# A change to a kernel

A Trainium2 kernel in raw Bass. Each change is traced through the code before it is run; then its result is given, and at the end why.

## The inputs

From the reference program:

~~~python
D_MODEL = 1024
BATCH = 1
SEQ = 256
DEPTH = 2
HEAD_DIM = 64
GROUP_HEADS = 4
GROUP_WIDTH = GROUP_HEADS * HEAD_DIM
N_GROUPS = 4
MIX_WIDTH = N_GROUPS * GROUP_WIDTH
ROPE_THETA = 10000.0
EPS = 1e-6
Q_BLOCK = 128
NEG = -1e30
MLA_Q_RANK = 192
MLA_KV_RANK = 128
MLA_NOPE = 64
MLA_ROPE = 32
MLA_V = 64
MLA_QK = MLA_NOPE + MLA_ROPE
SWA_KV_HEADS = 2
WINDOW = 128
MOBA_BLOCK = 256
MOBA_TOPK = 3
D_FF = 2816
CONV_WIDTH = 3
PLE_DIM = 256
SB_COLS = 3 * GROUP_WIDTH
MLA_COLS = MLA_Q_RANK + MLA_KV_RANK + MLA_ROPE
SWA_COLS = GROUP_WIDTH + 2 * SWA_KV_HEADS * HEAD_DIM
MOBA_COLS = 3 * GROUP_WIDTH
OFF_SB = 0
OFF_MLA = OFF_SB + SB_COLS
OFF_SWA = OFF_MLA + MLA_COLS
OFF_MOBA = OFF_SWA + SWA_COLS
N_IN = OFF_MOBA + MOBA_COLS
kernel_name = 'hybrid_parallel_head_groups_block'
_drawn_inputs = setup_inputs
def setup_inputs(seed: int = 0) -> dict:
    key = jax.random.key(seed)
    ks = jax.random.split(key, 32)
    f32 = jnp.float32
    def nrm(k, shape, fan_in):
        return jax.random.normal(k, shape, f32) * (fan_in ** -0.5)
    def gain(k, shape):
        return 1.0 + 0.05 * jax.random.normal(k, shape, f32)
    L = DEPTH
    return {
        'x': jax.random.normal(ks[0], (BATCH, SEQ, D_MODEL), f32),
        'p': jax.random.normal(ks[1], (DEPTH, BATCH, SEQ, PLE_DIM), f32),
        'positions': jnp.tile(jnp.arange(SEQ, dtype=jnp.int32)[None, :], (BATCH, 1)),
        'attn_norm': gain(ks[2], (L, D_MODEL)),
        'w_in': nrm(ks[3], (L, D_MODEL, N_IN), D_MODEL),
        'mla_q_norm': gain(ks[4], (L, MLA_Q_RANK)),
        'mla_w_uq': nrm(ks[5], (L, MLA_Q_RANK, GROUP_HEADS * MLA_QK), MLA_Q_RANK),
        'mla_kv_norm': gain(ks[6], (L, MLA_KV_RANK)),
        'mla_w_ukv': nrm(ks[7], (L, MLA_KV_RANK, GROUP_HEADS * (MLA_NOPE + MLA_V)), MLA_KV_RANK),
        'mla_q_gain': gain(ks[8], (L, MLA_QK)),
        'mla_k_gain': gain(ks[9], (L, MLA_QK)),
        'swa_q_gain': gain(ks[10], (L, HEAD_DIM)),
        'swa_k_gain': gain(ks[11], (L, HEAD_DIM)),
        'swa_sinks': 0.5 * jax.random.normal(ks[12], (L, GROUP_HEADS), f32),
        'moba_q_gain': gain(ks[13], (L, HEAD_DIM)),
        'moba_k_gain': gain(ks[14], (L, HEAD_DIM)),
        'group_norm': gain(ks[15], (L, MIX_WIDTH)),
        'w_o': nrm(ks[16], (L, MIX_WIDTH, D_MODEL), MIX_WIDTH * 2 * DEPTH),
        'ffn_norm': gain(ks[17], (L, D_MODEL)),
        'w_up': nrm(ks[18], (L, D_MODEL, 2 * D_FF), D_MODEL),
        'conv_w': nrm(ks[19], (L, CONV_WIDTH, 2 * D_FF), CONV_WIDTH),
        'conv_b': 0.01 * jax.random.normal(ks[20], (L, 2 * D_FF), f32),
        'w_down': nrm(ks[21], (L, D_FF, D_MODEL), D_FF * 2 * DEPTH),
        'ple_proj': nrm(ks[22], (L, PLE_DIM, D_MODEL), PLE_DIM * 2 * DEPTH),
        'ple_gate': nrm(ks[23], (L, D_MODEL, D_MODEL), D_MODEL),
    }
def setup_inputs(seed=0):
    import zlib
    import numpy as np
    out = dict(_drawn_inputs(seed))
    spreads = {}
    factors = {'mla_q_norm': 4.667,
     'mla_q_gain': 4.278,
     'mla_k_gain': 4.526,
     'swa_q_gain': 4.066,
     'swa_k_gain': 4.485,
     'swa_sinks': 64.0,
     'moba_q_gain': 4.8,
     'moba_k_gain': 4.567,
     'conv_b': 8.0}
    for name, (base, spread) in spreads.items():
        noise = np.random.default_rng([zlib.crc32(name.encode()), seed]).standard_normal(out[name].shape)
        drawn = base * np.exp(spread * noise) if base else spread * noise
        out[name] = __import__('jax').numpy.asarray(drawn.astype(out[name].dtype))
    for name, factor in factors.items():
        out[name] = (out[name] * factor).astype(out[name].dtype)
    return out
~~~

## The kernel

This version passes the check below. Parts that the changes do not touch are left out, as marked.

~~~python
from contextlib import ExitStack
import numpy as np
import concourse.bass as bass
from concourse import mybir
F32 = mybir.dt.float32
F32R = mybir.dt.float32r
BF16 = mybir.dt.bfloat16
I32 = mybir.dt.int32
ALU = mybir.AluOpType
ACT = mybir.ActivationFunctionType
AX = mybir.AxisListType
P = 128
D = 1024
SEQ = 256
DEPTH = 2
TT = SEQ // P
KT = D // P
H = 4
HD = 64
GW = H * HD
# ... lines 21 to 24 left out
NOPE, PE_DIM = 64, 32
QK = NOPE + PE_DIM
# ... lines 27 to 31 left out
OFF_MOBA = OFF_SWA + GW + 2 * 2 * HD
# ... lines 33 to 36 left out
S_MLAQ, S_MLAK = 256, 256 + QK
S_QN = S_MLAK + QK
# ... lines 39 to 77 left out
_at = [0]
def _cols(n):
    _at[0] += n
    return _at[0] - n
ST_X = _cols(8)
ST_L = _cols(8)
ST_PE = _cols(2)
ST_M = _cols(32)
ST_B = _cols(32)
ST_S = _cols(24)
RS_MLA, RS_MOBA, RS_SWA = _cols(8), _cols(8), _cols(8)
MX = _cols(8)
NB = _cols(8)
SNK = _cols(8)
DENS = [_cols(8) for _ in range(3)]
RDEN = _cols(8)
ST_G = _cols(16)
ST_ALL = _at[0]
GROUP_ORDER = [SB, MLA, MOBA, SWA]
PER_LAYER = {
    "x_squared": 8, "roots": 12, "hn_ready": 4, "xT_ready": 12, "hT_ready": 4, "diag_made": 1, "row_root": 1,
    "xT_high": 12, "xT_low": 12, "pr_ready": 6, "squared": 7, "sums_ready": 4, "ssk_ready": 1,
# ... lines 100 to 106 stand in the diff
    "wo_done": 3, "x_mid": 4, "low_copied": 2 * STEPS, "halves_summed": 2 * STEPS, "tap2": 4 * STEPS, "tap1": 4 * STEPS, "conv_done": 4 * STEPS,
    "silu": STEPS, "prod": STEPS, "g_high": STEPS, "g_low": STEPS,
    "proj_done": 3, "pp_ready": 4, "down_done": 3, "x_mlp": 4, "gate_ready": 3, "sigmoid": 4, "ple_term": 4,
    "x_done": 4, "tables": 1, "sg_landed": 16, "uq_landed": 16, "uq2_landed": 16,
    "ukv_landed": 16, "conv_landed": 16, "p_landed": 16, "ng_landed": 16,
}
PAIRED = (0, 2, 1, 3)
GROUPED = (0, 1, 2, 3)
EVEN_ODD = ((slice(0, HD), slice(0, H, 2)), (slice(HD, P), slice(1, H, 2)))
LOW_HIGH = ((slice(0, HD), slice(0, 2)), (slice(HD, P), slice(2, H)))
PART_BANKS = (5, 4, 6)
PART_COLS = (slice(512, 1024), slice(0, 512), slice(1024, 1536))
PARTS = 3
AT_START, AT_MIDDLE, AT_GATE = (4, 5, 6, 7), (0, 1, 2, 3), (4, 5, 6, 7)
PROJ_BANKS = (4, 6, 5, 7)
def part_heads(order, part):
    if part == 1:
        return slice(0, H)
    heads = order[part:part + 2]
    return slice(H + heads[0], H + heads[1] + 1, heads[1] - heads[0])
def build(nc, x_in, p_cols, positions, w_in, w_uq, w_ukv, attn_cols, norm_gains,
          small_gains, w_o, w_up, conv_cols, w_down, ple_proj, ple_gate, out):
    with ExitStack() as ctx:
# ... lines 130 to 141 left out
        hT = sb("hT", [P, KT, SEQ])
        hT_hl = sb("hT_hl", [P, KT * 2 * SEQ + UP_AT], F32R)
        sb("hT_edge", [P, 256 - UP_AT])
        gT_h = sb("gT_h", [P, 2, 2, SEQ], F32R)
        gT_l = sb("gT_l", [P, 2, 2, SEQ], F32R)
        with nc.sbuf_tensor("pT_l", [P, 2, SEQ], F32R) as pT_l:
            pass
        pT = sb("pT", [P, 2, SEQ])
        pT_h = sb("pT_h", [P, 2, SEQ], F32R)
        ng = sb("ng", [P, 2 * D])
        gcol = sb("gcol", [P, DEPTH, KT])
        rrow = sb("rrow", [P, SEQ])
        sg = sb("sg", [P, S_ROW])
        with nc.sbuf_tensor("uq_l", [P, 2, H * QK], F32R) as uq_l:
            pass
        uq = sb("uq", [P, 2, H * QK])
        with nc.sbuf_tensor("ukv_l", [P, H * 2 * HD], F32R) as ukv_l:
            pass
        ukv = sb("ukv", [P, H * 2 * HD])
        ukv_h = sb("ukv_h", [P, H * 2 * HD], F32R)
        conv = sb("conv", [P, 4, 2 * FT])
        ident = sb("ident", [P, P])
        ident_b = sb("ident_b", [P, P], BF16)
        causal = sb("causal", [P, P], BF16)
        above = sb("above", [P, P], BF16)
# ... lines 167 to 170 left out
        inv_freq = sb("inv_freq", [P, HD // 2])
        pos_i = sb("pos_i", [P, TT], I32)
        pos_f = sb("pos_f", [P, TT])
        rope_c = sb("rope_c", [P, TT, HD])
        rope_s = sb("rope_s", [P, TT, HD])
        rope_c32 = sb("rope_c32", [P, TT, PE_DIM])
        rope_s32 = sb("rope_s32", [P, TT, PE_DIM])
        gc = sb("gc", [P, 4, TT, HD])
        gs = sb("gs", [P, 4, TT, HD])
        pr = sb("pr", [P, 2, TT, 512])
        kpe = sb("kpe", [P, TT, PE_DIM])
        with nc.sbuf_tensor("g_late", [P, 2, STEPS - EARLY, 2, SEQ], F32R) as g_late:
# ... lines 183 to 185 left out
        mT = sb("mT", [P, 2, H, SEQ])
        v_moba = sb("v_moba", [P, TT, GW])
        v_swa = sb("v_swa", [P, TT, 2 * HD])
        v_sb = sb("v_sb", [P, TT, GW])
        rot = sb("rot", [P, TT, 512])
        uq_h = sb("uq_h", [P, 2, H * QK], F32R)
        tmp = sb("tmp", [P, 1024])
        qk_moba = sb("qk_moba", [P, H + 2, SEQ])
        qk_swa = sb("qk_swa", [P, H + 1, SEQ])
        qk_sb = sb("qk_sb", [P, H + 2, SEQ])
# ... lines 196 to 203 left out
        ps = ctx.enter_context(nc.psum_tensor("ps", [P, 8, 512], F32))
        mk = hT[:].rearrange("p k n -> p (k n)")[:, 0:TT * H * QK].rearrange(
# ... lines 206 to 216 left out
        hT_all, hU_all = (hT_hl[:, a:a + KT * 2 * SEQ].rearrange("p (k a n) -> p k a n", k=KT, a=2)
# ... lines 218 to 229 left out
        low_halves = [a[:, H:H + 2, :] for a in (qk_sb, qk_moba)]
# ... lines 231 to 245 left out
        F = {name: sem(name) for name in PER_LAYER}
# ... lines 247 to 256 left out
        def quarter(i):
            t, half = divmod(i, 2)
            return t, slice(half * 512, (half + 1) * 512)
# ... lines 260 to 273 left out
        def _(sp):
            for t in range(TT):
                sp.dma_start(x[:, t, :], x_in[0, t * P:(t + 1) * P, :]).then_inc(x_landed[t], 16)
            for layer in range(DEPTH):
# ... lines 278 to 284 left out
                def rows(w, k, n):
# ... lines 286 to 290 left out
                for u, (c, w, k, n) in enumerate(WIN_PARTS):
                    load(rows(w_in, k, n)[:, :, c:c + w], u)
                    if layer == 0 and u == M_SB_K:
                        load_small(sp, 0)
                for n, (k, m) in enumerate(WO_ROWS):
                    load(rows(w_o, k, m), U_WO + n)
                load(rows(ple_proj, 0, 2), U_PROJ)
# ... lines 298 to 302 left out
                for s in range(STEPS):
                    load(rows(w_down, 2 * s, 2), U_DOWN + s)
                for n, (k, m) in enumerate(GATE_ROWS):
                    load(rows(ple_gate, k, m), U_GATE + n)
# ... lines 307 to 312 left out
        def _(pool):
            for t, v in ((neg_half, -0.5), (ident, 0.0), (causal, 0.0), (above, 0.0),
                         (neg_tri, -1.0), (neg_ones, -1.0)):
                pool.memset(t[:], v).then_inc(consts_made, 1)
            for j in range(HD // 2):
                freq = float(np.float32(ROPE_THETA ** (-2.0 * j / HD)))
# ... lines 319 to 321 left out
            for t, op, fill, sign in ((ident, ALU.not_equal, 1.0, 1), (causal, ALU.is_ge, NEG, 1),
                                      (above, ALU.is_gt, NEG, -1), (neg_tri, ALU.is_ge, 0.0, 1)):
# ... lines 324 to 327 left out
            pool.tensor_copy(ident_b[:], ident[:]).then_inc(consts_made, 1)
# ... lines 329 to 339 left out
            for layer in range(DEPTH):
# ... lines 341 to 362 left out
                def heads_root(a, kh, rs, n):
                    m = TT * (H + kh)
                    pool.wait_ge(F["sums_ready"], base["sums_ready"] + n)
                    chained(mean(a, m, HD))
                    chained(inverse_root(a, m))
                    r = stat(a + m, m).rearrange("p (t h) -> p t h", t=TT)
                    query_scale(rs, r[:, :, 0:H], HD)
                if layer == 0:
                    pool.memset(uq[QR - P:P, 1, :], 0.0).then_inc(consts_made, 1)
                    pool.wait_ge(consts_made, 13)
                    for z in (qk_sb, qk_moba, qk_swa):
# ... lines 374 to 381 left out
                def make_tables():
                    for i, c in enumerate((S_SWAQ, S_SWAK, S_MOBAQ, S_MOBAK)):
                        def gain(a, n):
                            return sg[:, a:a + n].unsqueeze(1).broadcast_to([P, TT, n])
                        for o, table, g in (
                                (gc[:, i], rope_c[:], gain(c, HD)),
# ... lines 388 to 403 left out
                chained(mean(ST_M, 16, QK))
                chained(inverse_root(ST_M, 16))
                query_scale(RS_MLA, stat(ST_M + 16, 8).rearrange("p (t h) -> p t h", t=TT), QK)
# ... lines 407 to 419 left out
        def _(act):
# ... lines 421 to 425 left out
            for layer in range(DEPTH):
# ... lines 427 to 441 left out
                def x_high(n, banks, quarters=range(4)):
                    for k in quarters:
                        t, half = divmod(k, 2)
                        c = slice(4 * half, 4 * half + 4), slice(t * P, (t + 1) * P)
# ... lines 446 to 466 left out
                def exps(g, rs, den, order=PAIRED, parts=range(PARTS)):
# ... lines 468 to 471 left out
                    for part in parts:
                        act.wait_ge(F["softmax_bias"], base["softmax_bias"] + PARTS * g + part + 1)
                        cols = range(ST_ALL)[part_heads(order, part)]
                        w = PART_COLS[part]
                        w = (w.stop - w.start) // len(cols)
                        for i, col in enumerate(cols):
# ... lines 478 to 547 left out
                for t in range(TT):
                    copied(mq[:, t].rearrange("p h n -> p (h n)"), ps[:, 4 + 2 * t, 0:H * QK],
# ... lines 550 to 553 left out
                act.activation(rot[:, :, 0:H * QK], mq.rearrange("p t h n -> p t (h n)"),
# ... lines 555 to 563 left out
                for b in range(3):
                    c = slice(b * 512, (b + 1) * 512)
                    act.wait_ge(F["sb_z"], base["sb_z"] + b + 1)
                    act.activation(sb_e[:, c], ps[:, 4 + b, :], ACT.Abs).then_inc(F["sb_abs"], 1)
                for b in range(3):
                    c = slice(b * 512, (b + 1) * 512)
# ... lines 570 to 572 left out
                for b in range(3):
                    c = slice(b * 512, (b + 1) * 512)
# ... lines 575 to 582 left out
                def mT_out(t):
                    for a in range(2):
                        copied(mT[0:QK, a, :, t * P:(t + 1) * P],
                               ps[0:QK, a, :].rearrange("p (k n) -> p k n", k=H),
# ... lines 587 to 596 left out
                for b in range(3):
                    c = slice(b * 512, (b + 1) * 512)
# ... lines 599 to 613 left out
                for t in range(TT):
                    for rows, heads in EVEN_ODD:
                        copied(qk_moba[rows, heads, t * P:(t + 1) * P],
                               ps[rows, t, 0:256].rearrange("p (k n) -> p k n", k=2),
                               "moba_T", 1 + t, "mobaT_ready")
                    copied(qk_moba[:, H:H + 2, t * P:(t + 1) * P],
# ... lines 620 to 625 left out
                for t in range(TT):
                    for rows, heads in LOW_HIGH:
                        copied(qk_swa[rows, heads, t * P:(t + 1) * P],
                               ps[rows, 2 + t, 0:256].rearrange("p (k n) -> p k n", k=2),
                               "swa_T", 1 + t, "swaT_ready")
                    copied(qk_swa[:, H, t * P:(t + 1) * P], ps[:, 2 + t, 256:384],
# ... lines 632 to 643 left out
                exps(2, RS_SWA, DENS[2], GROUPED)
                act.wait_ge(F["sink_arg"], base["sink_arg"] + PARTS)
# ... lines 646 to 664 left out
                def low_half(s, half):
                    bank = 4 * (1 - s % 2) + 2 * half
                    unit_done(act, layer, unit_up(s, half))
                    act.activation(low_halves[half], ps[:, bank:bank + 2, SEQ:2 * SEQ], ACT.Copy
                                   ).then_inc(F["low_copied"], 1)
                def taps(s, half):
                    par, bank = s % 2, 4 * (1 - s % 2) + 2 * half
                    act.wait_ge(F["halves_summed"], base["halves_summed"] + 2 * s + half + 1)
                    for j in range(2):
                        f = s * 2 + half * FT + j
                        act.activation(cv[par][:, 2 * half + j, :], ps[:, bank + j, 0:SEQ],
# ... lines 676 to 723 left out
        def _(pe):
            pe.sem_inc(w_used, RING)
            pe.wait_ge(consts_made, 12)
            for layer in range(DEPTH):
# ... lines 728 to 737 left out
                def split_product(dst, a_h, a_l, b_h, b_l, start, stop):
                    pe.matmul(dst, a_h, b_h, start=start, stop=False, skip_group_check=True)
                    pe.matmul(dst, a_h, b_l, start=False, stop=False, skip_group_check=True)
                    return pe.matmul(dst, a_l, b_h, start=False, stop=stop,
                                     skip_group_check=True)
                def project_tile(u, t, banks, col, quarters=None, part=None):
                    (slot, high), (_, w, k0, n) = unit(u), WIN_PARTS[u]
                    if quarters is not None:
                        pe.wait_ge(F["hT_ready"], base["hT_ready"] + 2 * t + quarters + 1)
                    for i in part or range(n):
                        k, c, tok = k0 + i, slice(i * w, (i + 1) * w), slice(t * P, (t + 1) * P)
                        o = ps[:, banks[t], col:col + w]
                        if u in WHOLE:
                            mm = pe.matmul(o, hT[:, k, tok], raw[:, slot, c], start=k == 0,
                                           stop=k == KT - 1, skip_group_check=True)
# ... lines 753 to 761 left out
                def project_T(u, bank, columns=range(2), blocks=range(KT), halves=False):
                    slot, high = (u % DEEP, w_high(u)) if halves else unit(u)
                    for j in columns:
                        for k in blocks:
                            c = slice(k * 256 + j * P, k * 256 + (j + 1) * P)
                            mm = split_product(ps[:, bank, j * 256:(j + 1) * 256],
# ... lines 768 to 774 left out
                        if ready:
                            pe.wait_ge(F[ready[0]], base[ready[0]] + ready[1] + k + 1)
                        elif layer:
                            pe.wait_ge(F["x_done"], 4 * (layer - 1) + k + 1)
                        else:
                            pe.wait_ge(x_landed[t], 16)
                        for j in range(4):
                            c = (4 * half + j) * P
                            mm = pe.transpose(ps[:, banks[k], j * P:(j + 1) * P],
                                              src[:, t, c:c + P], ident[:])
                        mm.then_inc(F["xT_ready"], 1)
                def wide(u, n, k0, act_h, act_l, first, last, name=None):
                    slot, high = unit(u)
                    for b in range(4):
                        t, half = divmod(b, 2)
                        tok = slice(t * P, (t + 1) * P)
                        for k in range(n):
                            c = slice(k * D + half * 512, k * D + half * 512 + 512)
                            mm = split_product(ps[:, b, :],
                                               act_h[:, k0 + k, tok], act_l[:, k0 + k, tok],
                                               high[:, c], wl[:, slot, c],
                                               first and k == 0, last and k == n - 1)
# ... lines 797 to 803 stand in the diff
                            pe.matmul(o, q(h)[:, 0:P], k(h)[:, 0:P], start=(h == 0), stop=False,
                                      skip_group_check=True)
                            mm = pe.matmul(o, ident_b[:], causal[:], start=False, stop=True,
                                           skip_group_check=True)
                        return mm
                    def tile_1(heads, bank):
                        for i, h in enumerate(heads):
# ... lines 811 to 826 stand in the diff
                        for j in range(4):
                            c = PART_COLS[part].start + j * P
                            mm = pe.transpose(ps[:, PART_BANKS[part], j * P:(j + 1) * P],
                                              pb[:, c:c + P], ident[:])
                        mm.then_inc(F["probs_T"], 1)
                def pv(g, v, bank, order=PAIRED):
                    for part in range(PARTS):
                        pe.wait_ge(F["pt_ready"], base["pt_ready"] + PARTS * g + part + 1)
                        if part == 1:
                            for h in range(H):
                                pe.matmul(ps[:, bank, h * HD:(h + 1) * HD],
                                          pt[:, h * P:(h + 1) * P], v(h, 0), start=True,
                                          stop=True, skip_group_check=True)
                            continue
                        for i, h in enumerate(order[part:part + 2]):
                            for k in range(TT):
                                c = PART_COLS[part].start + i * 256 + k * P
                                mm = pe.matmul(ps[:, bank, 256 + h * HD:256 + (h + 1) * HD],
                                               pt[:, c:c + P], v(h, k), start=(k == 0),
                                               stop=(k == TT - 1), skip_group_check=True)
                    mm.then_inc(F["pv_ready"], 1)
                def latent_B(t, lows):
                    tok = slice(t * P, (t + 1) * P)
# ... lines 850 to 852 left out
                    for i in range(KT // 2):
                        k, c = KT // 2 + i, slice(i * MLA_COLS, (i + 1) * MLA_COLS)
                        o = ps[:, t, 0:MLA_COLS]
                        if lows:
                            mm = pe.matmul(o, hT_l[:, k, tok], pt_r[:, c], start=False,
                                           stop=k == KT - 1, skip_group_check=True)
                        else:
                            pe.matmul(o, hT_h[:, k, tok], pt_r[:, c], start=False, stop=False,
                                      skip_group_check=True)
                            pe.matmul(o, hT_h[:, k, tok], wl[:, M_MLA_B, c], start=False,
                                      stop=False, skip_group_check=True)
# ... lines 864 to 886 left out
                pe.matmul(ps[:, 7, 256:512], neg_ones[:], tmp[:, 768:1024], start=True,
                          stop=True, skip_group_check=True).then_inc(F["row_root"], 1)
                project_T(M_SB_K, 3, columns=(0,))
                for t in range(TT):
                    pe.wait_ge(F["lat_done"], base["lat_done"] + t + 1)
                    for n, (c, w) in enumerate(((0, P), (P, QR - P), (QR, KVR))):
                        mm = pe.transpose(ps[0:w, 4 + t, n * P:(n + 1) * P], pr[:, 0, t, c:c + w],
                                          ident[:])
                    mm.then_inc(F["lat_T"], 1)
                project_T(M_SB_K, 3, columns=(1,))
                if layer == 0:
                    pe.wait_ge(consts_made, 16)
                pe.wait_ge(F["up_low"], base["up_low"] + 2)
                pe.wait_ge(F["cT_low"], base["cT_low"] + 2)
                pe.wait_ge(F["rrow_ready"], base["rrow_ready"] + 1)
                for t in range(TT):
                    tok = slice(t * P, (t + 1) * P)
                    o = ps[:, 4 + 2 * t, 0:H * QK]
                    for k in range(2):
                        split_product(o, cT_h[:, k, tok], cT_l[:, k, tok], uq_h[:, k, :],
                                      uq_l[:, k, :], k == 0, k == 1)
                    split_product(ps[:, 5 + 2 * t, :], cT_h[:, 2, tok], cT_l[:, 2, tok],
                                  ukv_h[:], ukv_l[:], True, True).then_inc(F["mla_up"], 1)
                pe.wait_ge(F["pr_ready"], base["pr_ready"] + 2)
                project(M_SB_V, (0, 1), 0)
                pe.wait_ge(F["sbT_ready"], base["sbT_ready"] + 3)
                project(M_MOBA_A, (2, 3), 0)
# ... lines 914 to 933 stand in the diff
                        for h in range(H):
                            mm = pe.transpose(ps[0:QK, a, h * P:(h + 1) * P], src[:, t, h, :],
                                              ident[:])
                    mm.then_inc(F["mla_T"], 1)
                pe.wait_ge(F["v_ready"], base["v_ready"] + 2)
                pe.wait_ge(F["mla_qk"], base["mla_qk"] + 2)
                mla_T(0)
                project_tile(M_SWA_A, 0, SWA_BANKS, 0)
                pe.wait_ge(F["pr_ready"], base["pr_ready"] + 3)
                project_tile(M_SWA_A, 1, SWA_BANKS, 0)
                pe.wait_ge(F["mT_ready"], base["mT_ready"] + 2)
                mla_T(1)
                pe.wait_ge(signs_made, 2)
                pe.wait_ge(F["sp_low"], base["sp_low"] + 3)
                for b in range(2):
                    for j in range(2):
                        i = 2 * b + j
                        h = PAIRED[i]
                        o = ps[:, 4 + b, j * 256:(j + 1) * 256]
                        pe.matmul(o, neg_tri_r[:], sp_h[b][:, j * 256:(j + 1) * 256],
                                  start=False, stop=False, skip_group_check=True)
                        pe.matmul(o, neg_tri_r[:], pt_r[:, i * 256:(i + 1) * 256],
                                  start=False, stop=False, skip_group_check=True)
                        pe.matmul(o[:, P:256], neg_ones_r[:], sp_h[2][:, h * P:(h + 1) * P],
                                  start=False, stop=False, skip_group_check=True)
                        mm = pe.matmul(o[:, P:256], neg_ones_r[:],
                                       pt_r[:, 1024 + h * P:1024 + (h + 1) * P], start=False,
                                       stop=True, skip_group_check=True)
                    mm.then_inc(F["sb_minus"], 1)
                pe.matmul(ps[:, 6, :], neg_tri_r[:], sp_h[2], start=False, stop=False,
                          skip_group_check=True)
                pe.matmul(ps[:, 6, :], neg_tri_r[:], pt_r[:, 1024:1536], start=False, stop=True,
                          skip_group_check=True).then_inc(F["sb_minus"], 1)
# ... lines 967 to 969 left out
                for t in range(TT):
                    for h in range(H):
                        o = ps[:, 3, t * 256 + h * HD:t * 256 + (h + 1) * HD]
                        c = PAIRED.index(h) * 256 + t * P
                        mm = pe.matmul(o, sb_e[:, c:c + P], v_sb[:, 0, h * HD:(h + 1) * HD],
                                       start=True, stop=(t == 0), skip_group_check=True)
                        if t == 1:
                            mm = pe.matmul(o, sb_e[:, 1024 + h * P:1024 + (h + 1) * P],
                                           v_sb[:, 1, h * HD:(h + 1) * HD], start=False,
                                           stop=True, skip_group_check=True)
# ... lines 980 to 989 left out
                def project_out(n, banks=range(4)):
# ... lines 991 to 994 left out
                    for b in banks:
                        t, half = divmod(b, 2)
                        cols = [slice(k * D + half * 512, k * D + half * 512 + 512)
                                for k in range(m)]
                        tok = slice(t * P, (t + 1) * P)
                        if last and b == 0:
                            for k, c in enumerate(cols):
                                pe.matmul(ps[:, b, :], act_h[:, k0 % 2 + k, tok], high[:, c],
                                          start=False, stop=False, skip_group_check=True)
                                pe.matmul(ps[:, b, :], act_h[:, k0 % 2 + k, tok], wl[:, slot, c],
                                          start=False, stop=False, skip_group_check=True)
                            pe.wait_ge(F["mix_low"], base["mix_low"] + 4)
                            for k, c in enumerate(cols):
                                mm = pe.matmul(ps[:, b, :], act_l[:, k0 % 2 + k, tok], high[:, c],
                                               start=False, stop=k == m - 1,
                                               skip_group_check=True)
                        else:
                            for k, c in enumerate(cols):
                                mm = split_product(ps[:, b, :], act_h[:, k0 % 2 + k, tok],
                                                   act_l[:, k0 % 2 + k, tok], high[:, c],
                                                   wl[:, slot, c], n == 0 and k == 0,
                                                   last and k == m - 1)
                        if last and b < 3:
                            mm.then_inc(F["wo_done"], 1)
# ... lines 1019 to 1025 stand in the diff
                        mm = pe.transpose(ps[:, t, j * P:(j + 1) * P], rot[:, t, j * P:(j + 1) * P],
                                          ident[:])
                    mm.then_inc(F["moba_T"], 1)
                pe.wait_ge(F["pr_ready"], base["pr_ready"] + 6)
                pe.wait_ge(F["v_ready"], base["v_ready"] + 4)
                project_tile(M_MOBA_V, 0, (2, 3), 0)
                group_T(0)
                project_tile(M_MOBA_V, 1, (2, 3), 0, part=range(0, 4))
                probs_T(0)
                project_tile(M_MOBA_V, 1, (2, 3), 0, part=range(4, KT))
                pe.wait_ge(F["mix_low"], base["mix_low"] + 1)
                pv(0, lambda h, k: mkv[:, k, h, NOPE:], 7)
                pe.wait_ge(F["v_ready"], base["v_ready"] + 6)
                pe.wait_ge(F["swa_qk"], base["swa_qk"] + 1)
                for t in range(TT):
                    for j in range(3):
                        mm = pe.transpose(ps[:, 2 + t, j * P:(j + 1) * P],
# ... lines 1043 to 1049 stand in the diff
                group_T(1)
                project_out(0, (3,))
# ... lines 1052 to 1058 stand in the diff
                probs_T(2)
                pe.wait_ge(F["mix_low"], base["mix_low"] + 3)
                pv(2, lambda h, k: v_swa[:, k, (h // 2) * HD:(h // 2 + 1) * HD], 7,
                   GROUPED)
                project_out(2)
                project_out(3, (0, 1, 2))
                group_T(3)
                project_out(3, (3,))
                def project_p(n):
                    slot, _ = unit(U_PROJ)
                    t, half = divmod(n, 2)
                    for k in range(2):
                        c = slice(k * D + half * 512, k * D + half * 512 + 512)
                        tok = slice(t * P, (t + 1) * P)
                        mm = split_product(ps[:, PROJ_BANKS[n], :], pT_h[:, k, tok],
                                           pT_l[:, k, tok], proj_h[:, c], wl[:, slot, c],
                                           k == 0, k == 1)
                    if n < 3:
                        mm.then_inc(F["proj_done"], 1)
                    else:
                        mm.then_inc(w_used, 1)
                pe.wait_ge(F["mix_ready"], base["mix_ready"] + 4)
# ... lines 1081 to 1088 left out
                def up(s, half):
# ... lines 1090 to 1092 left out
                    for j in range(2):
# ... lines 1094 to 1096 left out
                        bank = 4 * (1 - s % 2) + 2 * half + j
                        o, o_l, both = ps[:, bank, 0:SEQ], ps[:, bank, SEQ:2 * SEQ], ps[:, bank, :]
                        cols = [slice(k * 256 + j * P, k * 256 + (j + 1) * P)
                                for k in range(KT)]
                        if s == 0 and half == 0 and j == 0:
                            pe.wait_ge(F["xT_low"], base["xT_low"] + 5)
                            for k, c in enumerate(cols):
                                if k % 4 == 0:
                                    pe.wait_ge(F["xT_high"], base["xT_high"] + 7 + k // 4)
                                pe.matmul(o, high[:, c], hU_h[:, k, :], start=k == 0,
                                          stop=False, skip_group_check=True)
                                pe.matmul(o, wl[:, slot, c], hU_h[:, k, :], start=False,
                                          stop=False, skip_group_check=True)
                            for k, c in enumerate(cols):
                                if k % 4 == 0:
                                    pe.wait_ge(F["xT_low"], base["xT_low"] + 7 + k // 4)
                                pe.matmul(o_l, high[:, c], hU_l[:, k, :], start=False,
                                          stop=k == KT - 1, skip_group_check=True)
                            continue
                        for k, c in enumerate(cols):
                            pe.matmul(both, high[:, c], hU_all[:, k].rearrange("p a n -> p (a n)"), start=k == 0,
                                      stop=False, skip_group_check=True)
                            mm = pe.matmul(o, wl[:, slot, c], hU_h[:, k, :], start=False,
                                           stop=k == KT - 1, skip_group_check=True)
# ... lines 1121 to 1131 left out
                for t in range(TT):
                    tok = slice(t * P, (t + 1) * P)
                    pe.wait_ge(F["xT_high"], base["xT_high"] + 8 + 2 * t + 1)
                    for half in range(2):
                        o = ps[:, 2 * t + half, :]
                        for k in range(GATE_ROWS[0][1]):
                            c = slice(k * D + half * 512, k * D + half * 512 + 512)
                            pe.matmul(o, hT_h[:, k, tok], high[:, c], start=k == 0,
                                      stop=False, skip_group_check=True)
                            pe.matmul(o, hT_h[:, k, tok], wl[:, slot, c], start=False,
                                      stop=False, skip_group_check=True)
                    pe.wait_ge(F["xT_low"], base["xT_low"] + 8 + 2 * t + 2)
                    for half in range(2):
                        o = ps[:, 2 * t + half, :]
                        for k in range(GATE_ROWS[0][1]):
                            c = slice(k * D + half * 512, k * D + half * 512 + 512)
                            mm = pe.matmul(o, hT_l[:, k, tok], high[:, c], start=False,
                                           stop=False, skip_group_check=True)
                mm.then_inc(w_used, 1)
                wide(U_GATE + 1, GATE_ROWS[1][1], GATE_ROWS[1][0], hT_h, hT_l, False, False)
                def gate(n, t, half):
                    (k0, m), (slot, high), b = GATE_ROWS[n], unit(U_GATE + n), 2 * t + half
                    tok = slice(t * P, (t + 1) * P)
                    for k in range(m):
                        c = slice(k * D + half * 512, k * D + half * 512 + 512)
# ... lines 1157 to 1173 left out
        def _(dve):
# ... lines 1175 to 1214 left out
            def turned(layer, k):
# ... lines 1216 to 1218 left out
                c = slice(4 * half, 4 * half + 4)
# ... lines 1220 to 1223 left out
            for layer in range(DEPTH):
# ... lines 1225 to 1232 left out
                def x_low(n, banks, quarters=range(4)):
                    for k in quarters:
                        t, half = divmod(k, 2)
                        o = (slice(None), slice(4 * half, 4 * half + 4), slice(t * P, (t + 1) * P))
# ... lines 1237 to 1242 left out
                def rotate(i, c, n):
                    w = HD // 2
                    def view(ap):
                        return ap[:, :, c:c + n * HD].rearrange("p t (h n) -> p t h n", h=n)
                    src, r, o = view(pr[:, 1]), view(rot), view(tmp2)
                    last = tt(r, src, gc[:, i].unsqueeze(2).broadcast_to([P, TT, n, HD]), ALU.mult)
# ... lines 1249 to 1254 left out
                def rotated(kh, name):
# ... lines 1256 to 1258 left out
                    for t in range(TT):
                        order = [ap[:, t, 0:GW].rearrange("p (a b n) -> p b a n", a=2, b=2)
                                 for ap in (rot, tmp2)]
                        tt(pr[:, 1, t, 0:GW].rearrange("p (b a n) -> p b a n", a=2, b=2),
                           *order, ALU.add)
                    n = slice(GW, GW + kh * HD)
# ... lines 1265 to 1284 left out
                def head_sums(a, kh, squares, k):
                    sums_made(dve.tensor_reduce(
                        stat(a, TT * (H + kh)),
                        squares[:, :, 0:(H + kh) * HD].rearrange("p t (h n) -> p t h n", n=HD),
                        AX.X, ALU.add), k)
                def keys_scaled(a, kh, root):
# ... lines 1291 to 1293 left out
                    k = pr[:, 1, :, GW:GW + kh * HD].rearrange("p t (h n) -> p t h n", h=kh)
                    chained(tt(k, k, r[:, :, H:H + kh].unsqueeze(3).broadcast_to([P, TT, kh, HD]),
                               ALU.mult))
                def row_max(g, rs, order=PAIRED, sinks=None):
                    if g:
                        dve.wait_ge(F["probs_ready"], base["probs_ready"] + 8 * g)
                    for part in range(PARTS):
                        heads = part_heads(order, part)
# ... lines 1302 to 1304 left out
                        dve.wait_ge(F["scores_ready"], base["scores_ready"] + PARTS * g + part + 1)
# ... lines 1306 to 1308 left out
                        if sinks is None:
                            stt(col(NB), col(MX), -1.0, col(rs), ALU.mult, ALU.mult
                                ).then_inc(F["softmax_bias"], 1)
# ... lines 1312 to 1316 left out
                        ts(col(NB), col(MX), -1.0, None, ALU.mult
                           ).then_inc(F["softmax_bias"], 1)
                        tt(col(SNK), sink, col(MX), ALU.subtract).then_inc(F["sink_arg"], 1)
# ... lines 1320 to 1331 left out
                def divided(n, bank, den, pv_n):
                    dve.wait_ge(F["pv_ready"], base["pv_ready"] + pv_n)
                    chained(dve.reciprocal(stat(RDEN, 8), stat(den, 8)))
                    tt(out_heads(n), ps[:, bank, :].rearrange("p (t h n) -> p t h n", t=TT, h=H),
                       stat(RDEN, 8).rearrange("p (t h) -> p t h", t=TT).unsqueeze(3)
                       .broadcast_to([P, TT, H, HD]), ALU.mult).then_inc(F["group_out"], 1)
# ... lines 1338 to 1370 left out
                def rope32(o, src, scratch, shape):
# ... lines 1372 to 1377 left out
                    at = [slice(None)] * (len(shape))
                    for a in range(2):
                        last = tt(two[(*at, slice(a * 16, a * 16 + 16))],
                                  src[(*at, slice(16 - a * 16, 32 - a * 16))],
# ... lines 1382 to 1385 left out
                chained(tt(kp, pr[:, 0, :, QR + KVR:MLA_COLS],
                           sg[:, S_MLAK + NOPE:S_MLAK + QK].unsqueeze(1)
# ... lines 1388 to 1392 left out
                for t in range(TT):
                    for j, (c, w, g) in enumerate(((0, QR, S_QN), (QR, KVR, S_KVN))):
# ... lines 1395 to 1403 left out
                for t in range(TT):
                    dve.wait_ge(F["cT_ready"], base["cT_ready"] + t + 1)
                    tok = slice(t * P, (t + 1) * P)
                    tt(cT_l[:, :, tok], ps[:, 4 + t, 0:384].rearrange("p (k n) -> p k n", k=3),
                       cT_h[:, :, tok].bitcast(F32), ALU.subtract).then_inc(F["cT_low"], 1)
                def sb_rooted(rows, heads, bank, scale):
                    c = ps[rows, bank, :].rearrange("p (k n) -> p k n", k=2)
                    stt(qk_sb[rows, heads, :], c, scale,
                        rrow[rows].unsqueeze(1).broadcast_to([rows.stop - rows.start, 2, SEQ]),
# ... lines 1413 to 1418 left out
                for rows, heads in EVEN_ODD:
                    sb_rooted(rows, heads, 2, HD ** -0.5)
                unit_done(dve, layer, M_SB_K)
                sb_rooted(slice(0, P), slice(H, H + 2), 3, 1.0)
                low(5)
                dve.wait_ge(F["squared"], base["squared"] + 5)
                dve.tensor_reduce(stat(ST_M, 8),
                                  rot[:, :, 0:H * QK].rearrange("p t (h n) -> p t h n", n=QK),
# ... lines 1427 to 1431 left out
                chained(tt(q8, q8, sg[:, S_MLAQ:S_MLAQ + QK].unsqueeze(1)
                           .broadcast_to([P, 8, QK]), ALU.mult))
                qpe = mq[:, :, :, NOPE:QK]
# ... lines 1435 to 1444 left out
                tt(mk[:, :, :, NOPE:QK], kpe[:].unsqueeze(2).broadcast_to([P, TT, H, PE_DIM]),
# ... lines 1446 to 1449 left out
                for b in range(3):
                    c = slice(b * 512, (b + 1) * 512)
# ... lines 1452 to 1458 left out
                for b in range(3):
                    c = slice(b * 512, (b + 1) * 512)
# ... lines 1461 to 1495 left out
                row_max(2, RS_SWA, GROUPED, S_SINK)
# ... lines 1497 to 1520 left out
                def summed(s, half):
                    bank = 4 * (1 - s % 2) + 2 * half
                    dve.wait_ge(F["low_copied"], base["low_copied"] + 2 * s + half + 1)
                    o = ps[:, bank:bank + 2, 0:SEQ]
                    tt(o, o, low_halves[half], ALU.add).then_inc(F["halves_summed"], 1)
                    dve.wait_ge(F["halves_summed"], base["halves_summed"] + 2 * s + half + 1)
                def taps(s, half):
                    par, bank = s % 2, 4 * (1 - s % 2) + 2 * half
                    for tap, name, before in ((1, "tap1", "tap2"), (0, "conv_done", "tap1")):
                        d = 2 - tap
                        for j in range(2):
                            i = 2 * half + j
                            f = s * 2 + half * FT + j
                            o = cv[par][:, i, d:SEQ]
                            dve.wait_ge(F[before], base[before] + s * 4 + i + 1)
                            stt(o, ps[:, bank + j, 0:SEQ - d], conv[:, tap, f:f + 1], o,
# ... lines 1537 to 1573 left out
def kernel(x, p, positions, attn_norm, w_in, mla_q_norm, mla_w_uq, mla_kv_norm, mla_w_ukv,
# ... lines 1575 to 1587 left out
    p_cols = a["p"][:, 0].transpose(0, 2, 1).reshape(DEPTH, PLE // P, P, SEQ).transpose(0, 2, 1, 3)
# ... lines 1589 to 1597 left out
    out = nc.dram_tensor("out", (1, SEQ, D), F32, kind="ExternalOutput").ap()
# ... lines 1599 to 1601 left out
~~~

## The check

Each version is built for the chip and then run in the instruction-level simulator with its race detector on. The run must end, and the outputs must be finite and agree with the reference within bounds. A version can fail by a data race, a semaphore race, a deadlock, NaN or inf, wrong values, a read of memory that it has not written, or a refusal by the build. The simulator fills memory that was never written with NaN and refuses most reads of bytes that still belong to an earlier tile.

## Change 1, to the kernel above

~~~diff
--- before.py
+++ after.py
@@ -100,7 +100,7 @@
     "lat_done": 2, "lat_T": 2, "cT_ready": 2, "mla_up": 2, "mla_up_ready": 4, "v_ready": 6,
     "mla_qk": 2, "mla_T": 2, "mT_ready": 4, "rrow_ready": 1, "uq_zero": 1, "up_high": 2, "up_low": 2, "cT_low": 2, "proj_high": 2, "proj_low": 2, "mla_high": 1, "mla_low": 1, "sbq_high": 1, "sbq_low": 1, "moba_qk": 1,
     "moba_T": 2, "mobaT_ready": 6, "swa_qk": 1, "swa_T": 2, "swaT_ready": 6, "sbT_ready": 3,
-    "scores_ready": 9, "softmax_bias": 9, "sink_arg": 3,
+    "scores_ready": 9, "upper_rows": 3, "softmax_bias": 9, "sink_arg": 3,
     "sink_exp": 1, "probs_ready": 24, "probs_T": 9, "pt_ready": 9, "pv_ready": 4,
     "group_out": 4, "group_sq": 8, "group_done": 4, "sb_z": 3, "sb_abs": 3, "sb_exp": 3,
     "sb_log": 3, "sb_soft": 3, "sp_high": 3, "sp_low": 3, "sb_minus": 3, "sb_probs": 3, "groups_T": 4, "mix_ready": 4, "mix_low": 4,
@@ -797,7 +797,7 @@
                         if b < 3 and name:
                             mm.then_inc(F[name], 1)
                     mm.then_inc(w_used, 1)
-                def scores(g, q, k, prev_mask, order=PAIRED):
+                def scores(g, q, k):
                     def tile_0(heads):
                         for h in heads:
                             o = ps[:, 4, h * P:(h + 1) * P]
@@ -811,16 +811,44 @@
                             o = ps[:, bank, i * 256:(i + 1) * 256]
                             pe.matmul(o, q(h)[:, P:SEQ], k(h)[:, 0:SEQ], start=(i == 0),
                                       stop=False, skip_group_check=True)
-                            if prev_mask is not None:
-                                pe.matmul(o[:, 0:P], ident_b[:], prev_mask[:], start=False,
-                                          stop=True, skip_group_check=True)
                             mm = pe.matmul(o[:, P:256], ident_b[:], causal[:], start=False,
                                            stop=True, skip_group_check=True)
                         return mm
-                    tile_0(order[0:2])
-                    tile_1(order[0:2], 5).then_inc(F["scores_ready"], 1)
-                    tile_0(order[2:4]).then_inc(F["scores_ready"], 1)
-                    tile_1(order[2:4], 6).then_inc(F["scores_ready"], 1)
+                    tile_0(PAIRED[0:2])
+                    tile_1(PAIRED[0:2], 5).then_inc(F["scores_ready"], 1)
+                    tile_0(PAIRED[2:4]).then_inc(F["scores_ready"], 1)
+                    tile_1(PAIRED[2:4], 6).then_inc(F["scores_ready"], 1)
+                def half_scores(g, q, k, prev_mask, order):
+                    for i in range(4):
+                        pe.matmul(ps[:, 4, i * P:(i + 1) * P], ident_b[:], causal[:],
+                                  start=(i == 0), stop=False, skip_group_check=True)
+                    for bank in (5, 6):
+                        for i in range(2):
+                            o = ps[:, bank, i * 256:(i + 1) * 256]
+                            if prev_mask is not None:
+                                pe.matmul(o[:, 0:P], ident_b[:], prev_mask[:], start=(i == 0),
+                                          stop=False, skip_group_check=True)
+                            pe.matmul(o[:, P:256], ident_b[:], causal[:],
+                                      start=(i == 0 and prev_mask is None), stop=False,
+                                      skip_group_check=True)
+                    def tile_0(i):
+                        h = order[i]
+                        return pe.matmul(ps[:, 4, h * P:(h + 1) * P], q(h)[:, 0:P], k(h)[:, 0:P],
+                                         start=False, stop=True, skip_group_check=True)
+                    def tile_1(i):
+                        h, j = order[i], i % 2
+                        return pe.matmul(ps[:, 5 + i // 2, j * 256:(j + 1) * 256],
+                                         q(h)[:, P:SEQ], k(h)[:, 0:SEQ], start=False, stop=True,
+                                         skip_group_check=True)
+                    tile_0(2)
+                    tile_1(0)
+                    tile_0(3).then_inc(F["upper_rows"], 1)
+                    tile_1(1).then_inc(F["scores_ready"], 1)
+                    tile_1(2)
+                    pe.wait_ge(F["upper_rows"], base["upper_rows"] + g + 1)
+                    tile_0(0)
+                    tile_1(3)
+                    tile_0(1).then_inc(F["scores_ready"], 2)
                 def probs_T(g):
                     for part, used in enumerate((2, 6, 8)):
                         pe.wait_ge(F["probs_ready"], base["probs_ready"] + 8 * g + used)
@@ -914,20 +942,28 @@
                 pe.wait_ge(F["mla_up_ready"], base["mla_up_ready"] + 4)
                 for b in range(2):
                     for j in range(2):
-                        h = PAIRED[2 * b + j]
-                        o = ps[:, 4 + b, j * 256:(j + 1) * 256]
-                        pe.matmul(o, qk_sb[:, H + h // 2, 0:P], qk_sb[:, h, :],
+                        pe.matmul(ps[:, 4 + b, j * 256:j * 256 + P], ident_b[:], above[:],
                                   start=(j == 0), stop=False, skip_group_check=True)
-                        mm = pe.matmul(o[:, 0:P], ident_b[:], above[:], start=False, stop=True,
-                                       skip_group_check=True)
-                    mm.then_inc(F["sb_z"], 1)
-                for i, h in enumerate(PAIRED):
-                    o = ps[:, 6, h * P:(h + 1) * P]
-                    pe.matmul(o, qk_sb[:, H + h // 2, P:SEQ], qk_sb[:, h, P:SEQ],
+                for i in range(4):
+                    pe.matmul(ps[:, 6, i * P:(i + 1) * P], ident_b[:], above[:],
                               start=(i == 0), stop=False, skip_group_check=True)
-                    mm = pe.matmul(o, ident_b[:], above[:], start=False, stop=True,
-                                   skip_group_check=True)
-                mm.then_inc(F["sb_z"], 1)
+                def sb_keys(i, tile):
+                    h = PAIRED[i]
+                    rows = slice((h % 2) * HD, (h % 2 + 1) * HD)
+                    o = (ps[:, 6, h * P:(h + 1) * P] if tile else
+                         ps[:, 4 + i // 2, (i % 2) * 256:(i % 2 + 1) * 256])
+                    return pe.matmul(o, qk_sb[rows, H + h // 2, tile * P:(tile + 1) * P],
+                                     qk_sb[rows, h, tile * P:SEQ], start=False, stop=False,
+                                     skip_group_check=True)
+                sb_keys(2, 1)
+                sb_keys(0, 0)
+                sb_keys(3, 1).then_inc(F["upper_rows"], 1)
+                sb_keys(1, 0).then_inc(F["sb_z"], 1)
+                sb_keys(2, 0)
+                pe.wait_ge(F["upper_rows"], base["upper_rows"] + 1)
+                sb_keys(0, 1)
+                sb_keys(3, 0).then_inc(F["sb_z"], 1)
+                sb_keys(1, 1).then_inc(F["sb_z"], 1)
                 project(M_MOBA_B, (2, 3), 0)
                 def mla_T(t):
                     for a, src in ((0, mq), (1, mk)):
@@ -1019,7 +1055,7 @@
                     if b == 3:
                         mm.then_inc(w_used, 1)
                 pe.wait_ge(F["mT_ready"], base["mT_ready"] + 4)
-                scores(0, lambda h: mT[0:QK, 0, h, :], lambda h: mT[0:QK, 1, h, :], None)
+                scores(0, lambda h: mT[0:QK, 0, h, :], lambda h: mT[0:QK, 1, h, :])
                 pe.wait_ge(F["moba_qk"], base["moba_qk"] + 1)
                 for t in range(TT):
                     for j in range(4):
@@ -1043,7 +1079,9 @@
                                           pr[:, 1, t, j * P:(j + 1) * P], ident[:])
                     mm.then_inc(F["swa_T"], 1)
                 pe.wait_ge(F["mobaT_ready"], base["mobaT_ready"] + 6)
-                scores(1, lambda h: qk_moba[:, h, :], lambda h: qk_moba[:, H + h // 2, :], None)
+                half_scores(1, lambda h: qk_moba[(h % 2) * HD:(h % 2 + 1) * HD, h, :],
+                            lambda h: qk_moba[(h % 2) * HD:(h % 2 + 1) * HD, H + h // 2, :],
+                            None, PAIRED)
                 project_out(0, (0, 1))
                 pe.wait_ge(F["swaT_ready"], base["swaT_ready"] + 6)
                 project_out(0, (2,))
@@ -1052,7 +1090,9 @@
                 probs_T(1)
                 pe.wait_ge(F["mix_low"], base["mix_low"] + 2)
                 pv(1, lambda h, k: v_moba[:, k, h * HD:(h + 1) * HD], 7)
-                scores(2, lambda h: qk_swa[:, h, :], lambda h: qk_swa[:, H, :], above, GROUPED)
+                half_scores(2, lambda h: qk_swa[(h // 2) * HD:(h // 2 + 1) * HD, h, :],
+                            lambda h: qk_swa[(h // 2) * HD:(h // 2 + 1) * HD, H, :],
+                            above, GROUPED)
                 project_out(1, (0, 1, 2))
                 group_T(2)
                 project_out(1, (3,))
~~~

### Trace

1. Hunks in order.
   - `PER_LAYER` gains `"upper_rows": 3`, one new semaphore.
   - `scores` loses `prev_mask` and `order` and uses `PAIRED`. `half_scores` is new: masks go first into PSUM banks 4, 5, 6, then 64-row matmuls with `start=False`, one `upper_rows` increment, one own wait, and `scores_ready` increments of 1 and 2.
   - The stick-breaking block (`sb_z`) takes the same shape, with `above` masks first, then `sb_keys` on banks 4, 5, 6.
   - The call `scores(0, ...)` drops `None`.
   - Calls for groups 1 and 2 become `half_scores`, with operands cut to 64 partitions of `qk_moba` and `qk_swa`.

2. Do the 64 rows hold the whole product? `EVEN_ODD` is rows 0:64 for heads 0, 2 and rows 64:128 for heads 1, 3. `qk_moba[rows, heads, ...]` and `sb_rooted(rows, heads, 2, ...)` fill exactly those. The slice `(h % 2) * HD` picks 0 for heads 0, 2 and 64 for 1, 3. Keys lie two heads to a 128-row tile, `H + h // 2`, so head 3 is tile H+1, rows 64:128. SWA uses `LOW_HIGH`: heads 0, 1 low and 2, 3 high, with keys in tile H; the slice `(h // 2) * HD` matches. The dropped rows must have been zeros in the old full product, which could only be right if the other key head was multiplied by zero (pool loop `for z in (qk_sb, qk_moba, qk_swa)`, its body left out). Both operands of each matmul start at the same partition, 0 or 64, a start the Trainium skill (tensor engine page) lists for row tiles. Values agree.

3. Which row tile writes which bank? The Trainium skill's PSUM page says different row tiles writing one bank and quadrant at once raise a collision, and software must keep them apart. `half_scores(1)`, `PAIRED = (0, 2, 1, 3)`, by issue:
   - `tile_0(2)`: head 1, upper, bank 4.
   - `tile_1(0)`: head 0, lower, bank 5.
   - `tile_0(3)`: head 3, upper, bank 4, `upper_rows` +1.
   - `tile_1(1)`: head 2, lower, bank 5, `scores_ready` +1.
   - `tile_1(2)`: head 1, upper, bank 6.
   - wait on `upper_rows`.
   - `tile_0(0)`: head 0, lower, bank 4.
   - `tile_1(3)`: head 3, upper, bank 6.
   - `tile_0(1)`: head 2, lower, bank 4, `scores_ready` +2.
   
   Bank 5 sees only lower and bank 6 only upper. Bank 4 changes from upper to lower, and the wait is met only when `tile_0(3)` has completed; `tile_0(2)` is on the same rows ahead of it. With `GROUPED`, `order[2]`, `order[3]` are heads 2, 3 (upper) and 0, 1 are lower: the same pattern.

4. Same question for the stick-breaking block. `sb_keys(2, 1)` is head 1, upper, bank 6; `(0, 0)` lower, bank 4; `(3, 1)` upper, bank 6, with `upper_rows`; `(1, 0)` lower, bank 4, `sb_z` 1; `(2, 0)` upper, bank 5; then the wait; `(0, 1)` lower, bank 6; `(3, 0)` upper, bank 5, `sb_z` 2; `(1, 1)` lower, bank 6, `sb_z` 3. Only bank 6 mixes row tiles, and the wait parts them. Readers take `ps[:, 4 + b, :]` after `sb_z` reaches b+1: bank 4 is full at 1, bank 5 at 2, bank 6 at 3.

5. Can a mask matmul collide with the first half matmul? A mask has contraction 128 through `ident_b`, so it uses all row groups, and a following 64-row tile shares rows with it. The tiles therefore cannot run side by side as disjoint row tiles do; the matmuls follow in queue order.

6. Are the `upper_rows` thresholds right? Per layer there are three increments: stick-breaking, group 1, group 2. The waits are base+1, base+1+1 = base+2, base+2+1 = base+3, each after its own increment on the same queue. `scores(0)` neither increments nor waits. The count 3 fits the table. The increment precedes its wait in program order, so no cycle arises.

7. `scores_ready`: `scores(0)` gives 3, groups 1 and 2 give 1 + 2 each, total 9 as declared. `row_max` waits for `PARTS * g + part + 1`; part 0 reads bank 5, parts 1 and 2 read banks 4 and 6. At 3g+1, bank 5 has its masks and both heads. The step by 2 covers thresholds 3g+2 and 3g+3.

8. Does the +2 on `tile_0(1)` (lower) cover `tile_1(3)` (upper, bank 6), which has no increment? The tensor engine page says matmuls complete in program order even across packed tiles, and that one increment on the last is sound. It covers bank 6.

9. Is +2 on a matmul legal? The Trainium skill's quick reference says compute semaphores increment by 1. That describes the ordinary case; the Bass rule says "can". The printed `pe.sem_inc(w_used, RING)` takes a larger amount, though as a separate instruction. Nothing printed shows an engine `then_inc` above 1, so this stays an open risk of a refusal.

10. Written bits. In group 1, bank 5: the mask at i=0 writes columns 128:256 with `start=True`, clearing the whole bank; the i=1 mask writes columns 384:512 and sets their bits. Then `tile_1(0)` writes 0:256 with `start=False`: 0:128 overwrite, 128:256 add. In group 2 `prev_mask` starts at i=0 and the causal mask has `start=False`, so it overwrites clear columns, and all 512 columns add later. Bank 4: four masks cover 512 columns after one clear. Stick-breaking banks 4, 5: masks on 0:128 and 256:384, so `sb_keys` adds there and overwrites the rest. No second `start=True` hits an open bank. The later `sb_minus` matmuls add onto set bits.

11. Do the early masks overwrite data still being read? They touch banks 4, 5, 6 earlier than the scores did. Before group 1, `pv(0, ...)` waited for all three `pt_ready` parts, so the transposed probabilities had left these banks, and `probs_T` had waited for `probs_ready` up to 8. Group 2 follows `pv(1, ...)`. The stick-breaking masks follow the wait for `mla_up_ready` at 4, the copies out of banks 4 to 7.

12. Arithmetic: `NEG` first then a finite score gives the same sum as the reverse, -1e30 masked and the plain score elsewhere. `causal`, `above` and `ident_b` are older constants, awaited through `consts_made`. Operand waits `mobaT_ready` 6 stays in front of group 1, `swaT_ready` 6 precedes group 2.

13. Weighing: the riskiest new access is the lower-row write of bank 4 (bank 6 in stick-breaking) after upper-row writes, closed by `pe.wait_ge(F["upper_rows"], ...)`. Values, bits and counts close. What remains is the increment by 2 and how strictly completion across row tiles is modelled. The forecast is a pass.

Verdict before the run: it passes the check (chance of passing: 82 in 100).

### Result

The version passed the check. It also gave the right result on a Trainium2 chip.

## Why change 1 passed

A near version failed with a data race:

~~~text
PsumBankConflict: PSUM bank conflict (core 0): PE WRITE(ps) and the earlier PE WRITE(ps) both use PSUM bank 6, partitions 0-31, and nothing orders them: the earlier instruction is PE instruction #236 and engine PE is only synchronized with PE instructions through #153. PSUM collision: two Tensor Engine matmuls from different row tiles (stationary operands at SBUF partitions 64 and 0, tiling mode 64x128) write the same PSUM bank quadrant (partitions 0-127 and 0-127) without ordering. The PE array runs different row tiles of one tiling mode concurrently; on trn2 this is NRT error 1004 (PSUM_COLLISION) at 4 or more fp32 columns per matmul and silently wrong sums at 1-2 columns.
[cut]
~~~

From that version to this one:

~~~diff
--- before.py
+++ after.py
@@ -101,5 +101,5 @@
     "mla_qk": 2, "mla_T": 2, "mT_ready": 4, "rrow_ready": 1, "uq_zero": 1, "up_high": 2, "up_low": 2, "cT_low": 2, "proj_high": 2, "proj_low": 2, "mla_high": 1, "mla_low": 1, "sbq_high": 1, "sbq_low": 1, "moba_qk": 1,
     "moba_T": 2, "mobaT_ready": 6, "swa_qk": 1, "swa_T": 2, "swaT_ready": 6, "sbT_ready": 3,
-    "scores_ready": 9, "softmax_bias": 9, "sink_arg": 3,
+    "scores_ready": 9, "upper_rows": 3, "softmax_bias": 9, "sink_arg": 3,
     "sink_exp": 1, "probs_ready": 24, "probs_T": 9, "pt_ready": 9, "pv_ready": 4,
     "group_out": 4, "group_sq": 8, "group_done": 4, "sb_z": 3, "sb_abs": 3, "sb_exp": 3,
@@ -819,5 +819,5 @@
                     tile_0(PAIRED[2:4]).then_inc(F["scores_ready"], 1)
                     tile_1(PAIRED[2:4], 6).then_inc(F["scores_ready"], 1)
-                def half_scores(q, k, prev_mask, order):
+                def half_scores(g, q, k, prev_mask, order):
                     for i in range(4):
                         pe.matmul(ps[:, 4, i * P:(i + 1) * P], ident_b[:], causal[:],
@@ -843,7 +843,8 @@
                     tile_0(2)
                     tile_1(0)
-                    tile_0(3)
+                    tile_0(3).then_inc(F["upper_rows"], 1)
                     tile_1(1).then_inc(F["scores_ready"], 1)
                     tile_1(2)
+                    pe.wait_ge(F["upper_rows"], base["upper_rows"] + g + 1)
                     tile_0(0)
                     tile_1(3)
@@ -957,7 +958,8 @@
                 sb_keys(2, 1)
                 sb_keys(0, 0)
-                sb_keys(3, 1)
+                sb_keys(3, 1).then_inc(F["upper_rows"], 1)
                 sb_keys(1, 0).then_inc(F["sb_z"], 1)
                 sb_keys(2, 0)
+                pe.wait_ge(F["upper_rows"], base["upper_rows"] + 1)
                 sb_keys(0, 1)
                 sb_keys(3, 0).then_inc(F["sb_z"], 1)
@@ -1078,5 +1080,5 @@
                     mm.then_inc(F["swa_T"], 1)
                 pe.wait_ge(F["mobaT_ready"], base["mobaT_ready"] + 6)
-                half_scores(lambda h: qk_moba[(h % 2) * HD:(h % 2 + 1) * HD, h, :],
+                half_scores(1, lambda h: qk_moba[(h % 2) * HD:(h % 2 + 1) * HD, h, :],
                             lambda h: qk_moba[(h % 2) * HD:(h % 2 + 1) * HD, H + h // 2, :],
                             None, PAIRED)
@@ -1089,5 +1091,5 @@
                 pe.wait_ge(F["mix_low"], base["mix_low"] + 2)
                 pv(1, lambda h, k: v_moba[:, k, h * HD:(h + 1) * HD], 7)
-                half_scores(lambda h: qk_swa[(h // 2) * HD:(h // 2 + 1) * HD, h, :],
+                half_scores(2, lambda h: qk_swa[(h // 2) * HD:(h // 2 + 1) * HD, h, :],
                             lambda h: qk_swa[(h // 2) * HD:(h // 2 + 1) * HD, H, :],
                             above, GROUPED)
~~~

The half-height matmuls take 64 partitions, so heads fall into two row tiles, starting at partitions 0 and 64. The deciding rule, on the PSUM skill page and in the message: two row tiles of one tiling mode may not write one bank and quadrant unordered.

Three places mix them. In stick-breaking, bank 6 gets `sb_keys(2, 1)` and `sb_keys(3, 1)` from partition 64, then `sb_keys(0, 1)` and `sb_keys(1, 1)` from 0. In both `half_scores` calls, bank 4 gets `tile_0(2)` and `tile_0(3)` from 64, then `tile_0(0)` and `tile_0(1)` from 0. Each is parted by an `upper_rows` increment on the last upper write and a `pe.wait_ge` before the first lower one. Every other bank in these blocks keeps to one row tile.

The near version lacked those increments and waits. Its message names bank 6 and stationary operands at 64 and 0. Among the changed blocks only stick-breaking mixes row tiles in bank 6, so the later write is likely `sb_keys(0, 1)`, the earlier `sb_keys(2, 1)` or `sb_keys(3, 1)`. Bank 4 without its waits: not run beyond that first stop.

Before the change every matmul here contracted all 128 partitions (96 for `mT`), so 64-row tiles did not arise in these score banks. The chip gave the right result for this version.

The trace in hindsight. The forecast was right. Steps 3 and 4 decided it: they listed each half matmul by row tile and bank, found bank 4 in `half_scores` and bank 6 in stick-breaking as the only mixed ones, and closed both with the `upper_rows` wait. The pass settles step 9's doubt: `then_inc(F["scores_ready"], 2)` on a matmul was accepted by the build and gave the right result on the chip. Step 2's zeros in the unused rows and step 11's copies out of the banks rest partly on left-out lines. Step 5's claim that full-height masks cannot run beside half tiles is an inference from shared rows.

To carry over. When a 128-partition contraction is cut into 64-partition matmuls, list each matmul's operand start partition and its PSUM bank in issue order. Wherever one bank and quadrant passes from one row tile to the other of the same tiling mode, look for a wait or an explicit drain that covers the last write by the first row tile.
